# A change to a kernel

A Trainium2 kernel in raw Bass. Each change is traced through the code before it is run; then its result is given, and at the end why.

## The inputs

From the reference program:

~~~python
D_MODEL = 1024
BATCH = 1
SEQ = 256
DEPTH = 2
DEC_BATCH = 8
DEC_SEQ = 8
PAST_LEN = 2048
PAGE_SIZE = 128
ROPE_THETA = 500000.0
RMS_EPS = 1e-6
Q_BLOCK = 128
D_FF = 2816
H_A = 8
DH_A = 64
W_A = H_A * DH_A
LORA_W = 32
LORA_A = 32
LORA_G = 96
GN_EPS = 64e-5
A_COLS = 3 * W_A + LORA_W + LORA_A + LORA_G
H_B = 8
DH_B = 64
W_B = H_B * DH_B
DILATED_GROUPS = ((128, 1), (512, 4), (2048, 16))
N_GROUPS_B = len(DILATED_GROUPS)
WIN_MAX = max(w for w, _ in DILATED_GROUPS)
ROT_B = DH_B // 4
B_COLS = (N_GROUPS_B + 2) * W_B
H_C = 8
DNOPE = 64
DROPE = 32
DV = 64
Q_LORA = 384
KV_LORA = 256
W_C = H_C * DV
C_COLS = Q_LORA + KV_LORA + DROPE
N_BRANCH = 3
GATE_COLS = N_BRANCH * D_MODEL
IN_COLS = A_COLS + B_COLS + C_COLS + GATE_COLS
kernel_name = 'hybrid_rwkv7_dilated_mla_decode_step'
~~~

The reference program's inputs, by name, type and shape:

~~~text
x_prompt: float32 [1, 256, 1024]
x_sample: float32 [8, 8, 1024]
cache_mla_ckv: float32 [2, 160, 128, 256]
cache_mla_krope: float32 [2, 160, 128, 32]
cache_swa_k: float32 [2, 8, 2048, 8, 64]
cache_swa_v: float32 [2, 8, 2048, 8, 64]
state_rwkv_wkv: float32 [2, 8, 8, 64, 64]
state_rwkv_shift: float32 [2, 8, 1696]
page_table: int32 [8, 16]
w_in: float32 [2, 1024, 8000]
b_gate: float32 [2, 3072]
w_branch_a: float32 [2, 512, 1024]
w_branch_b: float32 [2, 512, 1024]
w_branch_c: float32 [2, 512, 1024]
w_out: float32 [2, 1024, 1024]
a_mu: float32 [2, 1696]
a_w0: float32 [2, 512]
a_w2: float32 [2, 32, 512]
a_a0: float32 [2, 512]
a_a2: float32 [2, 32, 512]
a_g2: float32 [2, 96, 512]
a_kk: float32 [2, 512]
a_ka: float32 [2, 512]
a_rk: float32 [2, 8, 64]
a_ln_w: float32 [2, 512]
a_ln_b: float32 [2, 512]
c_q_norm: float32 [2, 384]
c_q_up: float32 [2, 384, 768]
c_kv_norm: float32 [2, 256]
c_kv_up: float32 [2, 256, 1024]
f1_wg: float32 [2, 1024, 2816]
f1_wu: float32 [2, 1024, 2816]
f1_wd: float32 [2, 2816, 1024]
f2_wg: float32 [2, 1024, 2816]
f2_wu: float32 [2, 1024, 2816]
f2_wd: float32 [2, 2816, 1024]
n_f1_pre: float32 [2, 1024]
n_f1_post: float32 [2, 1024]
n_mix_pre: float32 [2, 1024]
n_mix_post: float32 [2, 1024]
n_f2_pre: float32 [2, 1024]
n_f2_post: float32 [2, 1024]
~~~

## The kernel

This version passes the check below. Parts that the changes do not touch are left out, as marked.

~~~python
from contextlib import ExitStack
import numpy as np
import concourse.bass as bass
from concourse import mybir
F32 = mybir.dt.float32
I32 = mybir.dt.int32
ALU = mybir.AluOpType
ACT = mybir.ActivationFunctionType
AX = mybir.AxisListType.X
P = 128
D_MODEL, DEPTH, D_FF = 1024, 2, 2816
SEQ, NB, TS, PAST, PAGE, N_POOL = 256, 8, 8, 2048, 128, 160
NS = NB * TS
T = SEQ + NS
KD, KF = D_MODEL // P, D_FF // P
H, DH = 8, 64
W_A = H * DH
A_COLS, B_COLS, C_COLS = 3 * W_A + 160, 5 * W_A, 672
Q_LORA, KV_LORA, DROPE, DNOPE = 384, 256, 32, 64
CB, CC, CG = A_COLS, A_COLS + B_COLS, A_COLS + B_COLS + C_COLS
ROT, N_PAGES = 8, PAST // PAGE
# ... lines 22 to 24 left out
TOK_TILES = [(0, 0, P), (1, P, P), (2, SEQ, NS)]
# ... lines 26 to 52 left out
        at, w = CONST[name]
# ... lines 54 to 65 left out
    for tag, half in (("b", ROT), ("c", DROPE // 2)):
# ... lines 67 to 114 left out
ROOTS = {t: i + 1 for i, t in enumerate(("f1_pre", "f1_post", "mix_pre", "kk", "y", "mix_post", "f2_pre", "f2_post"))}
NORMS = {t: i + 1 for i, t in enumerate(("f1_pre", "f1_post", "mix_pre", "mix_post", "f2_pre", "f2_post"))}
PRES = {t: i + 1 for i, t in enumerate(("f1_pre", "mix_pre", "f2_pre"))}
FFN0, DOWN0, PROMPT0 = {"f1": 0, "f2": KF}, {"f1": 0, "mix": KD, "f2": 2 * KD}, {"swp": 0, "mlp": 2 * H}
NSLOT = 3
# ... lines 120 to 126 stand in the diff
SWK, SWV = SW_TILES * W_A, SW_TILES * W_A
def weight_units(io):
    out = []
    def cols(w, k, c0, c1):
        return lambda l: w[bass.ds(l, 1), :, c0:c1].rearrange("a (k p) n -> p (a k) n", p=P), k, c1 - c0
# ... lines 132 to 138 left out
    for u, (c0, c1) in enumerate([(0, 512), (512, 1024), (1024, 1536), (1536, 1696)]):
        out.append((("pa", u), [cols(io["w_in"], KD, c0, c1)]))
    for u, (c0, c1) in enumerate([(CC, CC + 512), (CC + 512, CG)] + [(CB + 512 * i, CB + 512 * i + 512) for i in range(5)]):
        out.append((("pbc", u), [cols(io["w_in"], KD, c0, c1)]))
# ... lines 143 to 147 left out
        out.append((("wo", u), [cols(io["w_out"], KD, 512 * u, 512 * u + 512)]))
    ffn("f2")
    return out
# ... lines 151 to 157 stand in the diff
    return slot, before
STEPS = (
    "G", "L", "a_ready", "bonus_in", "bonus_ss", "br_ev", "brm", "ckvT",
    "ckvT_ev", "cqT", "dTT", "down_d", "down_y", "exps", "ffn_a", "ffn_gu", "ffn_sg", "g_ev", "g_ready", "gate",
    "h", "hs", "kk0", "kk_max", "kk_sq", "kk_ss", "kt_T", "kt_act", "kt_dve", "kvT", "kvT_ev", "latent_ms",
    "latent_root", "lora_g", "lora_wa", "lt_T", "lt_act", "lt_dve", "masked", "prods", "q_ev", "series", "state", "t_ev", "vb", "x2_ev", "xp", "y_out", "logs", "mixed", "ml_PT", "ml_done",
    "ml_exp", "ml_mm", "ml_nm", "ml_oT", "ml_olT", "ml_osb", "ml_own", "ml_div", "ml_p", "ml_prep", "ml_pt", "ml_pv", "ml_s", "ml_yc",
    "norm_sums", "normed", "pa", "pa_zeroed", "pam", "pbc_ev", "pbc_mm", "pgm", "prompt_T", "prompt_e",
    "prompt_mm", "prompt_nm", "prompt_o", "prompt_ol", "prompt_olev", "prompt_p", "prompt_pt", "prompt_s",
    "prompt_y", "q_rope", "q_rows", "qcT", "qcT_ev", "qkT", "qk_ev", "ql", "ql_ev", "qrow_ev", "rhs_ev", "solved", "roots", "rows", "rows_ready", "rwkv_done", "squared", "streams", "sw_PT", "sw_e", "sw_masked",
# ... lines 168 to 170 left out
def build(nc, io):
    SCB, SCC = DH ** -0.5, (DNOPE + DROPE) ** -0.5
    with ExitStack() as ctx:
# ... lines 174 to 181 left out
        kvn = sb("kvn", KV_LORA)
        ya, yb, yc_flat = [sb(n, 4 * T)[:, :] for n in ("ya", "yb", "yc")]
        ya, yb, yc = [v.rearrange("p (k t) -> p k t", k=4) for v in (ya, yb, yc_flat)]
        lora = sb("lora", 2 * W_A)
        sml = sb("sml", 16)
        big = sb("big", 7680)
        ring = sb("ring", NSLOT * SLOT)
        reg = sb("reg", 17408)
# ... lines 190 to 192 left out
        ps = ctx.enter_context(nc.psum_tensor("ps", [P, 8, 512], F32))
        def C(name, rows=P):
            at, w = CONST[name]
            return cst[0:rows, at:at + w]
        def pp(name, m, rows=P):
            return par[0:rows, PAR[name][0] + m:PAR[name][0] + m + 1]
        def cut(buf, at, a, b, rows=P):
            return buf[0:rows, at:at + a * b].rearrange("p (a b) -> p a b", a=a)
        ident, ones, onesblk = C("ident"), C("ones"), C("onesblk")
# ... lines 202 to 207 stand in the diff
        mt = cut(reg, 4096, KD, T)
        pa = cut(reg, 9696, NAT, PADT)
        xs = cut(big, 0, NAT, T)
        th, sgd = big[:, 7040:7040 + T], big[:, 7360:7360 + T]
        shin, lastT = cut(yc_flat, 0, NAT, NB), cut(yc_flat, 112, NAT, 9)
        R_ = [cut(reg, 9696 + 1280 * i, 4, T) for i in range(6)]
        B_ = [cut(big, 4480 + 1280 * i, 4, T) for i in range(2)]
        S_ = [R_[2], B_[0], R_[4], R_[1], B_[1], yb, R_[0], R_[3], ya, R_[5]]
        ZR = reg[:, 9696:9696 + 2560].rearrange("p (z m t) -> p z m t", z=2, m=4)
        Hsam, Hp, ZHT = cut(big, 0, 4, NB * DH), cut(big, 2048, 4, DH), cut(big, 2304, 4, CHUNK)
        XA = big[:, 3840:4864].rearrange("p (k m x c) -> p k m x c", k=2, m=4, x=2)
        Xo = big[:, 4864:5632].rearrange("p (i m c) -> p i m c", i=3, m=4)
        Gs, X4, RHS, U, RH = [cut(big, 5632 + 256 * i, 4, CHUNK) for i in range(5)]
        UV = big[:, 3840:5888].rearrange("p (i x b v) -> p i x b v", i=2, x=2, b=NB)
        VB = [cut(ring, 8192 + 512 * i, 8, CHUNK) for i in range(2)]
        KDr = [cut(ring, 9216 + 256 * i, 4, CHUNK) for i in range(2)]
        RB = [cut(ring, 9728 + 256 * i, 4, CHUNK) for i in range(2)]
        KKRK = [cut(ring, 10240 + 512 * i, 4, 2 * CHUNK) for i in range(2)]
        TTT = [ring[:, 11264 + 512 * i:11776 + 512 * i].rearrange("p (m x c) -> p m x c", m=4, x=2) for i in range(2)]
        PBc = cut(reg, 0, 3, C_COLS)
        PBq = cut(reg, 2016, 3, 2048)
# ... lines 229 to 235 stand in the diff
        OLp = [cut(ring, 10904 + 256 * i, 2, P) for i in range(2)]
        Kw = cut(big, 0, SW_TILES, W_A)
        Vw = [cut(ring, 5120 * i, SW_TILES, W_A) for i in range(2)]
        Qbd = reg[:, 14816:14816 + 1536].rearrange("p (b g c n) -> p b g c n", b=NB, g=3, c=4)
        Sw = [reg[:, 4064 + SW_COLS * i:4064 + SW_COLS * (i + 1)] for i in range(2)]
        KTw = [cut(big, 5120, 4, 512), cut(reg, 2016, 4, 512)]
        PTw = cut(ring, 10240, SW_TILES, P)
        Ow = big[:, 7168:7168 + P]
        PnF = big[:, 7296:7296 + NS]
        PTn = big[0:NS, 7360:7360 + P]
# ... lines 246 to 251 left out
        ckvT = cut(reg, 16448, 3, T)
# ... lines 253 to 269 left out
        s_dve = sem("vector_step")
        s_par, s_sml, s_out = sem("params_in"), sem("small_in"), sem("rows_out")
        s_slot = [sem(f"weights_in_{i}") for i in range(NSLOT)]
# ... lines 273 to 278 left out
        S = {n: sem(n) for n in STEPS}
        per_layer = [s_dve, s_par, s_sml, s_out, s_state, s_wkv, s_shin, s_shout] + s_vw + s_kw + s_slot + list(S.values())
        units = weight_units(io)
        slot_of, before = weight_slots(units)
# ... lines 283 to 293 left out
        def wslot(name, k, n, at=0):
# ... lines 295 to 309 left out
        def states_out(sp, l):
            sp.wait_ge(S["state"], 5)
            for r in range(2):
                half = slice(64 * r, 64 * r + 64)
                sp.dma_start(lay(io["o_wkv_p"], l).rearrange("a p (m r) v -> p r (a m) v", r=2)[:, r], Hp[half]).then_inc(s_wkv, 16)
                sp.dma_start(lay(io["o_wkv_s"], l)[:, r].rearrange("a p n v -> p (a n) v"), Hsam[half]).then_inc(s_wkv, 16)
# ... lines 316 to 321 stand in the diff
                if name.startswith("swa"):
                    for b in range(NB):
# ... lines 324 to 328 left out
            def window(cache, b, part):
                src = lay(cache, l)[:, b].rearrange("a (p r) n -> p (a r) n", r=16)
                if part < 2:
# ... lines 332 to 360 left out
        def _(sp):
# ... lines 362 to 366 left out
            with sp.Fori(0, DEPTH) as l:
                sp.dma_start(par[:, :], lay(io["params"], l).rearrange("a p n -> p (a n)")).then_inc(s_par, 16)
                sp.dma_start(kvn[:, :], lay(io["c_kv_norm"], l).rearrange("a n -> (a n)").partition_broadcast(P)).then_inc(s_par, 16)
# ... lines 370 to 405 left out
        def _(pool):
            with pool.Fori(0, DEPTH) as l:
# ... lines 408 to 421 left out
                for b in range(NB):
# ... lines 423 to 432 left out
                    for half in range(2):
                        pool.indirect_dma_start(out=KRc[b % 4][half].rearrange("p n c -> p (n c)"), out_offset=None, in_=src, in_offset=rows_of(1 + half)).then_inc(s_kr[b % 4], 16)
# ... lines 435 to 437 left out
        def _(pe):
            pe.wait_ge(s_once, ONCE)
            def mm(out, lhsT, rhs, first=True, last=True):
                return pe.matmul(out, lhsT, rhs, start=first, stop=last, skip_group_check=True)
            def tr(out, in_, rows=P):
                return pe.transpose(out, in_, ident[0:rows, 0:rows])
# ... lines 444 to 494 left out
            def fill(count):
                for n in range(filled[0], min(filled[0] + count, 21 * KD)):
                    filled[0] = n + 1
                    unit, k = n // KD, n % KD
                    u, (_, t0, rows) = ("pbc", unit // 3), TOK_TILES[unit % 3]
                    cols = 160 if u[1] == 1 else 512
                    if k == 0:
                        pe.wait_ge(*landed(u))
                        if unit >= 2:
                            pe.wait_ge(S["pbc_ev"], unit - 1)
                    q = mm(ps[0:rows, 6 + unit % 2, 0:cols], h[:, k, t0:t0 + rows], wslot(u, KD, cols)[:, k, :], k == 0, k == KD - 1)
                    if k == KD - 1:
                        q.then_inc(S["pbc_mm"], 1)
            def rwkv():
# ... lines 509 to 533 left out
                for r in range(6):
# ... lines 535 to 543 left out
                    fill(FILL_STEP)
# ... lines 545 to 548 left out
                    fill(FILL_STEP)
                    if r < 5:
                        blocks(r)
                    fill(FILL_STEP)
# ... lines 553 to 570 stand in the diff
            unit = C("ist")
            def each(f):
                for m in range(4):
# ... lines 574 to 612 left out
            def rhs(g):
# ... lines 614 to 616 left out
                pe.wait_ge(S["state"], g)
# ... lines 618 to 624 left out
            def sample_rhs(g):
                pe.wait_ge(s_state, 32)
                pe.wait_ge(S["state"], g)
# ... lines 628 to 668 left out
            def sample_states():
                for m in range(4):
# ... lines 671 to 674 left out
                    for R in (slice(0, 64), slice(64, 128)):
                        q = mm(ps[R, m, :], KDr[0][R, m], ve[R], False, True)
# ... lines 677 to 697 stand in the diff
                    if n >= 2:
                        pe.wait_ge(S["prompt_s"], n - 1)
                    for g in range(3):
                        col = (n % 2) * 1024 + g * 256
                        o = ps[:, col // 512, col % 512:col % 512 + (t + 1) * P]
                        q = mm(o, qT[r0:r0 + 64, 4 * g + hd // 2, t * P:t * P + P], kT[r0:r0 + 64, hd // 2, 0:(t + 1) * P])
                    q.then_inc(S["prompt_mm"], 1)
                def values(n):
                    hd = n % H
                    pe.wait_ge(S["prompt_pt"], n + 1)
                    if n >= 2:
                        pe.wait_ge(S["prompt_y"], n - 1)
                    r0 = 64 * (hd % 2)
                    for i in range(n // H + 1):
                        q = mm(ps[r0:r0 + 64, 6 + n % 2, 0:P], PBv[:, i, hd * 64:hd * 64 + 64], PTp[n % 2][:, i, :], i == 0, i == n // H)
                    q.then_inc(S["prompt_o"], 1)
                scores(0)
                scores(1)
                for n in range(17):
                    if n + 2 < 16:
                        scores(n + 2)
                    if n < 16:
                        pe.wait_ge(S["prompt_p"], n + 1)
                        for i in range(n // H + 1):
                            q = tr(ps[:, 4 + n % 2, i * P:i * P + P], Pc[n % 2][:, i * P:i * P + P])
                        q.then_inc(S["prompt_T"], 1)
                    if n:
# ... lines 725 to 730 stand in the diff
                    for c in range(4):
                        if c >= 2:
# ... lines 733 to 735 left out
                        for t in range(SW_PARTS[part]):
                            q = tr(ps[:, 4 + c % 2, t * P:t * P + P], Kw[:, 4 * part + t, c * P:c * P + P])
# ... lines 738 to 743 stand in the diff
                    pe.wait_ge(S["kt_dve"], n + 1)
                    kt, nt = KTw[n % 2], SW_PARTS[part]
                    tail = lambda c, a: kt[:, c, 0:nt * P].rearrange("p (t k) -> p t k", t=nt)[:, :, a:P]
                    o = lambda c, bank, at, w: ps[32 * c:32 * c + 2 * TS, bank, at:at + w]
                    if part < 2:
                        for c in range(4):
                            mm(o(c, part, 0, 512), Qbd[:, b, 2, c, :], kt[:, c, :])
                        for c in range(4):
                            mm(o(c, 2, P * part, P), Qbd[:, b, 1, c, :], tail(c, 96))
# ... lines 753 to 789 left out
                def by_channel(b):
                    pe.wait_ge(S["sw_own"], b + 1)
                    tr(ps[:, 7, P:2 * P], Ow).then_inc(S["sw_y"], 1)
                transposes(0)
                for n in range(3 * NB + 6):
                    b, part = n // 3, n % 3
# ... lines 796 to 839 left out
            def ml_prompt():
                pe.wait_ge(S["ml_prep"], 1)
                def scores(n):
# ... lines 843 to 849 left out
                    mm(o, qcT[64:96, hd, t * P:t * P + P], ckvT[64:96, 2, 0:w], False, True).then_inc(S["prompt_mm"], 1)
# ... lines 851 to 882 left out
            def ml_sample():
# ... lines 884 to 904 left out
                def scores(n):
# ... lines 906 to 920 left out
                    if a == 1:
# ... lines 922 to 927 left out
                        mm(o, QRz[64:96, 2, b, :], ckvT[64:96, 2, tk], False, True).then_inc(S["ml_s"], 1)
# ... lines 929 to 940 left out
                def values(b):
# ... lines 942 to 946 left out
                    mm(o(0), PTl, PBc[0:NS, 2, Q_LORA:Q_LORA + KV_LORA], False, True).then_inc(S["ml_pv"], 1)
# ... lines 948 to 1023 left out
        def _(act):
            act.wait_ge(s_once, ONCE)
            def root(tag, v, src, eps=None):
                act.activation(v, src, ACT.Ln, **({} if eps is None else {"bias": C("eps")[:, eps:eps + 1]})).then_inc(S["logs"], 1)
                act.wait_ge(S["logs"], ROOTS[tag])
                act.activation(v, v, ACT.Exp, scale=-0.5).then_inc(S["roots"], 1)
# ... lines 1030 to 1034 left out
            def square_x(tag, f=None):
                if not f:
                    logs_table()
                for k in range(KD):
                    if f:
                        act.wait_ge(S["x_" + f], k + 1)
                    act.activation(sqb[:, k, :], x[:, k, :], ACT.Square, scale=D_MODEL ** -0.5).then_inc(S["squared"], 1)
                norm(tag)
            def down(f, half):
                logs_table()
                for m in range(KD):
                    act.wait_ge(S["down_d"], DOWN0[f] + m + 1)
                    act.activation(yt[:, m, :], ps[:, m % 4, 0:T], ACT.Copy, scale=pp(f + "_post", m))
                    act.activation(h[:, m, :], ps[:, m % 4, 0:T], ACT.Square, scale=D_MODEL ** -0.5 / half).then_inc(S["down_y"], 1)
# ... lines 1049 to 1056 left out
            def rwkv():
                act.wait_ge(s_par, 16 * 5)
                act.wait_ge(S["pa_zeroed"], 1)
                for m, (_, rows) in enumerate(A_TILES):
                    act.wait_ge(S["pam"], m + 1)
                    act.activation(pa[0:rows, m, 1:1 + SEQ], ps[0:rows, m % 6, 0:SEQ], ACT.Copy)
                    act.activation(pa[0:rows, m, 1 + SEQ:].rearrange("p (b j) -> p b j", b=NB)[:, :, 1:], ps[0:rows, m % 6, SEQ:T].rearrange("p (b j) -> p b j", b=NB), ACT.Copy).then_inc(S["pa"], 1)
# ... lines 1064 to 1067 left out
                act.activation(S_[9], S_[8], ACT.Square).then_inc(S["kk_sq"], 1)
                rows_out(FILL[0] // KD)
                for m in range(4):
                    act.wait_ge(S["lora_wa"], m + 1)
                    act.activation(S_[0][:, m, :], ps[:, 2 * m % 6, 0:T], ACT.Sigmoid, bias=pp("a_w0", m))
                    act.activation(S_[1][:, m, :], ps[:, (2 * m + 1) % 6, 0:T], ACT.Sigmoid, bias=pp("a_a0", m)).then_inc(S["a_ready"], 1)
# ... lines 1074 to 1076 left out
                act.activation(S_[2], ps[:, 2:6, 0:T], ACT.Copy).then_inc(S["g_ready"], 1)
# ... lines 1078 to 1080 left out
                act.activation(S_[6], S_[4], ACT.Exp)
                act.activation(S_[7], S_[3], ACT.Exp, scale=-1.0).then_inc(S["exps"], 1)
                act.wait_ge(S["kk_max"], 1)
                root("kk", S_[9], S_[9])
                rows_out(sum(FILL[:4]) // KD)
                rows_out(sum(FILL) // KD)
                for r in range(6):
                    g = r - 1
                    if r < 5:
                        if r >= 2:
# ... lines 1091 to 1096 stand in the diff
                    if 1 <= r < 5:
                        act.wait_ge(S["y"], g + 1)
                        act.activation(S_[8][:, :, g * CHUNK:(g + 1) * CHUNK], ps[:, 4, 256:512].rearrange("p (m t) -> p m t", m=4), ACT.Copy).then_inc(S["y_out"], 1)
                    if r < 5:
                        rows_out(projected(r, 3))
                    if r < 4:
                        for i in range(3):
                            act.wait_ge(S["G"], 3 * r + i + 1)
                            act.activation(Gs.rearrange("p m c -> p (m c)"), ps[:, 0, 0:256], ACT.Copy).then_inc(S["g_ev"], 1)
                            rows_out(projected(r, 5 + 2 * i))
                act.wait_ge(S["zh"], 1)
                both = ps[:, 4, :].rearrange("p (m b z j) -> p z (m b) j", m=4, b=NB, z=2)
# ... lines 1109 to 1119 stand in the diff
                    projected_out[0] = n + 1
                    u, (i, _, rows) = n // 3, TOK_TILES[n % 3]
                    act.wait_ge(S["pbc_mm"], n + 1)
# ... lines 1123 to 1140 stand in the diff
                    scores = Sp[n % 2][:, :, 0:(n // H + 1) * P]
                    act.activation(scores, scores, ACT.Exp, scale=SCB, bias=sml[:, 2 + n % 2:3 + n % 2], accum_out=sml[:, 4 + n % 2:5 + n % 2]).then_inc(S["prompt_e"], 1)
            def sw_sample():
                def keys_out(n):
                    w = P * SW_PARTS[n % 3]
                    for c in range(3):
                        act.wait_ge(S["kt_T"], 4 * n + c + 1)
# ... lines 1148 to 1153 stand in the diff
                    if n + 1 < 3 * NB:
                        keys_out(n + 1)
                    if n % 3 == 0 and n:
                        b = n // 3 - 1
                        act.wait_ge(S["sw_nm"], b + 1)
                        act.activation(Sw[b % 2], Sw[b % 2], ACT.Exp, scale=SCB, bias=sml[:, 2:3], accum_out=sml[:, 4:5]).then_inc(S["sw_e"], 1)
            def latent_prep():
                act.wait_ge(S["q_rows"], 1)
                n = 0
                for i, _, rows in TOK_TILES:
                    for j in range(2):
                        act.activation(qrow[0:rows, i, j * 384:j * 384 + 384], ps[0:rows, n, 0:384], ACT.Copy).then_inc(S["qrow_ev"], 1)
                        n += 1
                for hd in range(H):
                    act.wait_ge(S["qcT"], hd + 1)
                    act.activation(qcT[0:96, hd, :], ps[0:96, hd % 4, 0:T], ACT.Copy).then_inc(S["qcT_ev"], 1)
                for n in range(16):
# ... lines 1171 to 1173 left out
                    act.activation(QL[:, c, :, TS * hd:TS * hd + TS], ps[:, 4 + n % 4, SEQ:T].rearrange("p (b j) -> p b j", b=NB), ACT.Copy).then_inc(S["ql_ev"], 1)
            def ml_prompt():
                for n in range(16):
                    act.wait_ge(S["prompt_nm"], 2 * H + n + 1)
                    scores = Sp[n % 2][:, 0, 0:(n // H + 1) * P]
                    act.activation(scores, scores, ACT.Exp, scale=SCC, bias=sml[:, 2 + n % 2:3 + n % 2], accum_out=sml[:, 4 + n % 2:5 + n % 2]).then_inc(S["prompt_e"], 1)
            def ml_sample():
                def pages_out(n):
# ... lines 1182 to 1185 left out
                    for e in range(first + first % 2, first + 5 - a, 2):
                        act.wait_ge(S["lt_T"], e + 1)
                        act.activation(evicted(n, e), ps[:, 4, :], ACT.Copy).then_inc(S["lt_act"], 1)
                pages_out(0)
                for n in range(2 * NB + 3):
                    b, a = n // 2, n % 2
                    if a == 0 and b >= 2:
                        act.wait_ge(S["ml_pv"], b - 1)
                        act.activation(Osb, ps[:, 7, 0:KV_LORA], ACT.Copy).then_inc(S["ml_osb"], 1)
                    if n + 1 < 2 * NB:
                        pages_out(n + 1)
                    if a == 0 and 1 <= b <= NB:
# ... lines 1198 to 1202 left out
                        act.activation(Pown, Pown, ACT.Exp, scale=SCC, bias=sml[0:NS, 4:5], accum_out=sml[0:NS, 10:11]).then_inc(S["ml_exp"], 1)
# ... lines 1204 to 1224 left out
        def _(dve):
            dve.wait_ge(s_once, ONCE)
            dve.tensor_scalar(pidf[:, 0:NB], ptab[:, :], 8.0, C("pdiv"), ALU.mult, ALU.add).then_inc(s_index, 1)
# ... lines 1228 to 1233 left out
            def link(ins):
                chain[0] += 1
                ins.then_inc(s_dve, 1)
                dve.wait_ge(s_dve, chain[0])
            def root(tag):
                dve.wait_ge(S["roots"], ROOTS[tag])
# ... lines 1240 to 1244 left out
            def post(tag, f):
# ... lines 1246 to 1252 left out
                for j in range(KD // 2):
# ... lines 1254 to 1257 left out
                    dve.tensor_tensor(x[:, 2 * j:2 * j + 2, :], x[:, 2 * j:2 * j + 2, :], yt[:, 2 * j:2 * j + 2, :], ALU.add).then_inc(S["x_" + f], 2)
# ... lines 1259 to 1267 left out
            def rwkv():
# ... lines 1269 to 1299 left out
                dve.tensor_tensor(S_[4], S_[3], S_[0], ALU.subtract).then_inc(S["L"], 1)
                dve.wait_ge(S["L"], 1)
                dve.wait_ge(S["kk_ss"], 1)
                dve.tensor_scalar(S_[9], ps[:, 0:4, 0:T], 1e-24, None, ALU.max).then_inc(S["kk_max"], 1)
# ... lines 1304 to 1321 left out
                dve.tensor_tensor(S_[9], ps[:, 0:4, 0:T], v, ALU.mult).then_inc(S["streams"], 1)
                dve.wait_ge(S["streams"], 1)
                link(dve.memset(Hp, 0.0))
                for r in range(6):
# ... lines 1326 to 1336 left out
                    if 1 <= r < 5:
                        state(g)
                    if r < 5:
                        inverses(r)
                sample_states()
# ... lines 1342 to 1351 stand in the diff
                link(dve.tensor_tensor(Y, Y, S_[9], ALU.add))
                dve.tensor_tensor(ya, Y, S_[2], ALU.mult).then_inc(S["rwkv_done"], 1)
# ... lines 1354 to 1374 left out
            def series(g):
# ... lines 1376 to 1378 left out
                for i in range(2):
# ... lines 1380 to 1382 left out
                    q = dve.tensor_tensor(Q, cube[:, :, 0:3:2], Q, ALU.add)
                q.then_inc(S["q_ev"], 1)
                dve.wait_ge(S["q_ev"], g + 1)
            def inverses(g):
                W = TTT[g % 2]
                for i, bank in enumerate((2, 1, 3, 2) if g < 4 else (2,)):
                    if i:
                        dve.wait_ge(S["dTT"], 3 * g + i)
                    else:
# ... lines 1392 to 1397 stand in the diff
            def u_out(g):
                dve.wait_ge(S["solved"], 2 * g + 2)
                dve.tensor_scalar(U, quarter(4 if g == 4 else 5, 0), -1.0, None, ALU.mult).then_inc(S["u_ev"], 1)
                dve.wait_ge(S["u_ev"], g + 1)
            def state(g):
                dve.wait_ge(S["h"], g + 1)
                link(dve.tensor_tensor(Hp, quarter(5, 256), Hp, ALU.add))
                el = S_[5][:, :, (g + 1) * CHUNK - 1:(g + 1) * CHUNK].to_broadcast([P, 4, DH])
                dve.tensor_tensor(Hp, Hp, el, ALU.mult).then_inc(S["state"], 1)
                dve.wait_ge(S["state"], g + 1)
            def sample_states():
# ... lines 1409 to 1417 left out
                dve.tensor_tensor(S_[8][:, :, SEQ:T], quarter(5, 256), RH, ALU.add).then_inc(S["y_out"], 1)
# ... lines 1419 to 1426 left out
                q.then_inc(S["state"], 1)
                dve.wait_ge(S["state"], 5)
            def rope(v, heads, half, cos, sin, tmp):
                rows = v.shape[0]
                a, b = v[:, :, 0:half], v[:, :, half:2 * half]
                cos, sin = [c.unsqueeze(1).to_broadcast([rows, heads, half]) for c in (cos, sin)]
                n = heads * half
                t = [tmp[0:rows, i * n:i * n + n].rearrange("p (h d) -> p h d", h=heads) for i in range(4)]
                dve.tensor_tensor(t[0], a, cos, ALU.mult)
                dve.tensor_tensor(t[1], b, sin, ALU.mult)
                dve.tensor_tensor(t[2], b, cos, ALU.mult)
# ... lines 1438 to 1465 stand in the diff
                dve.wait_ge(S["prompt_s"], base + n + 1)
                dve.tensor_scalar(sml[:, 2 + i:3 + i], sml[:, i:i + 1], -(SCB if tag == "swp" else SCC), None, ALU.mult).then_inc(S["prompt_nm"], 1)
# ... lines 1468 to 1514 left out
            def sw_sample():
# ... lines 1516 to 1530 left out
                def masked(b):
                    Sb = Sw[b % 2]
                    dve.wait_ge(S["sw_mm"], 3 * b + 3)
                    dve.tensor_tensor_reduce(Sb, ps[:, 0:4, :].rearrange("p b k -> p (b k)")[:, 0:SW_COLS], C("sws"), 1.0, NEG,
                                             ALU.add, ALU.max, sml[:, 0:1]).then_inc(S["sw_masked"], 1)
                    dve.wait_ge(S["sw_masked"], b + 1)
                    dve.tensor_scalar(sml[:, 2:3], sml[:, 0:1], -SCB, None, ALU.mult).then_inc(S["sw_nm"], 1)
                    dve.wait_ge(S["sw_nm"], b + 1)
                def groups(b):
                    Sb = Sw[b % 2]
                    part = lambda at, t, w: Sb[:, at:at + t * w].rearrange("p (t k) -> p t k", t=t)
# ... lines 1542 to 1551 left out
                    dve.tensor_tensor(o, o, own[:, 2], ALU.add).then_inc(S["sw_p"], 1)
# ... lines 1553 to 1560 left out
                def divided(b):
                    dve.wait_ge(S["sw_pv"], b + 1)
                    dve.tensor_scalar(Ow, ps[:, 7, 0:P], sml[:, 6 + b % 2:7 + b % 2], None, ALU.mult).then_inc(S["sw_own"], 1)
# ... lines 1564 to 1573 left out
                for n in range(3 * NB + 6):
                    b, part = n // 3, n % 3
# ... lines 1576 to 1590 left out
            def latent_prep():
# ... lines 1592 to 1600 left out
                for i, _, rows in TOK_TILES:
                    v = qrow[0:rows, i, :].rearrange("p (h d) -> p h d", h=H)[:, :, DNOPE:]
                    rope(v, H, DROPE // 2, C("cosc")[0:rows, 16 * i:16 * i + 16], C("sinc")[0:rows, 16 * i:16 * i + 16], rt2).then_inc(S["q_rope"], 1)
# ... lines 1604 to 1613 left out
            def ml_sample():
# ... lines 1615 to 1622 left out
                def own_scores(b):
                    dve.wait_ge(S["ml_s"], b + 1)
                    dve.tensor_tensor(Pown, ps[0:NS, 7, 256:256 + TS], C("mls", NS), ALU.add).then_inc(S["ml_own"], 1)
                    dve.wait_ge(S["ml_own"], b + 1)
                def maximum(b):
# ... lines 1628 to 1633 left out
                    dve.tensor_scalar(sml[NS:P, 4:5], sml[0:NS, 3:4], -SCC, None, ALU.mult).then_inc(S["ml_nm"], 1)
# ... lines 1635 to 1641 left out
                def divisor(b):
# ... lines 1643 to 1646 left out
                    dve.tensor_scalar(Div[b % 2], C("ist"), sml[:, 12:13], None, ALU.mult).then_inc(S["ml_div"], 1)
# ... lines 1648 to 1677 left out
            def mix():
                for n in range(24):
# ... lines 1680 to 1684 left out
                    else:
                        link(dve.tensor_tensor(gates[:, n, :], ps[:, m, 0:T], gates[:, n, :], ALU.mult))
                        dve.tensor_tensor(mt[:, m, :], gates[:, n, :], mt[:, m, :], ALU.add).then_inc(S["br_ev"], 1)
                        dve.wait_ge(S["br_ev"], n + 1)
                post("mix_post", "mix")
            with dve.Fori(0, DEPTH) as l:
                dve.wait_ge(s_par, 16 * 5)
                dve.tensor_copy(pidx[:, :], pidf[:, :]).then_inc(S["pages_ready"], 1)
                dve.wait_ge(S["pages_ready"], 1)
                dve.tensor_scalar(pidf[:, 0:NB], pidf[:, 0:NB], float(8 * N_POOL), None, ALU.add)
# ... lines 1695 to 1701 stand in the diff
                prompt_attention("mlp", yc, True)
                ml_sample()
# ... lines 1704 to 1709 left out
_OUT = {"yT": (P, KD, T), "o_ckv_p": (DEPTH, 1, SEQ, KV_LORA), "o_ckv_s": (DEPTH, NB, TS, KV_LORA),
        "o_krope_p": (DEPTH, 1, SEQ, DROPE), "o_krope_s": (DEPTH, NB, TS, DROPE),
# ... lines 1712 to 1720 left out
        for m, (c0, rows) in enumerate(tiles):
# ... lines 1722 to 1750 left out
    rows = np.concatenate([o["o_shift"][:, :n, m] for m, (_, n) in enumerate(A_TILES)], axis=1)
# ... lines 1752 to 1759 left out
~~~

## The check

Each version is built for the chip and then run in the instruction-level simulator with its race detector on. The run must end, and the outputs must be finite and agree with the reference within bounds. A version can fail by a data race, a semaphore race, a deadlock, NaN or inf, wrong values, a read of memory that it has not written, or a refusal by the build. The simulator fills memory that was never written with NaN and refuses most reads of bytes that still belong to an earlier tile. The race detector takes semaphore waits and drains, with what follows from them, as order. Queue order serves between TensorE's matmuls and transposes, except in the row-tile case below; on another engine it does not order a compute instruction's write after an earlier compute instruction's read, whatever the distance. It also counts as data races, when nothing orders them, two engines on one PSUM bank and 32-partition quadrant, reads included; two matmuls from different row tiles of one tiling mode into one bank and quadrant; and two Pool instructions in which different Q7 cores both read or both write the same 16 partitions, the cores being counted from each operand's start partition. A wait on an engine's compute instruction covers its earlier compute instructions. Most reads of SBUF or PSUM bytes last written under another tensor's name are refused, padding included.

## Change 1, to the kernel above

~~~diff
--- before.py
+++ after.py
@@ -120,7 +120,7 @@
 N_ROWS_OUT = 16 * (4 + 2 * NB + 2)
 ONCE = 16 * (2 + 8)
 SLOT = 4096
-FILL = (8, 8, 8, 16, 16)
+FILL = (8, 8, 8, 16, 24)
 FILL_STEP = 2
 def projected(r, step):
     return min(21, (sum(FILL) + FILL_STEP * (10 * min(r, 4) + 4 * (r == 5) + step + 1)) // KD)
@@ -151,7 +151,7 @@
 def weight_slots(units):
     slot, last, before = [], {}, []
     for i, (name, _) in enumerate(units):
-        at = name[1] % 2 if name[0] == "pbc" else i % NSLOT
+        at = (2, 0, 1, 0, 1, 0, 1)[name[1]] if name[0] == "pbc" else i % NSLOT
         before.append(last.get(at))
         slot.append(at)
         last[at] = i
@@ -202,6 +202,7 @@
         act_t = cut(big, 0, KF, T)
         sqb = cut(big, 0, KD, T)
         yt = cut(reg, 0, KD, T)
+        y_sq, y_root = cut(big, 5120, 4, T), cut(big, 6400, 4, T)
         sg2 = cut(reg, 2560, 2, T)
         rstd = reg[:, 3200:3200 + T]
         gates = cut(big, 0, 24, T)
@@ -229,7 +230,7 @@
         PBv = cut(reg, 8160, 3, W_A)
         qT = cut(reg, 9696, 12, T)
         kT = cut(reg, 13536, 4, T)
-        rt = reg[:, 14816:14816 + 1024]
+        rt = yc_flat[:, 256:256 + 1024]
         Sp = [ring[:, 8344 + 768 * i:9112 + 768 * i].rearrange("p (g k) -> p g k", g=3) for i in range(2)]
         Pc = [ring[:, 9880 + 256 * i:10136 + 256 * i] for i in range(2)]
         PTp = [cut(ring, 10392 + 256 * i, 2, P) for i in range(2)]
@@ -316,6 +317,7 @@
             sp.wait_ge(s_wkv, 16 * 4)
         def attention_sync(sp, l):
             sp.wait_ge(S["rows_ready"], 3)
+            sp.wait_ge(S["pbc_ev"], 21)
             for name, src in (("swa_k", PBq[:, :, 1536:2048]), ("swa_v", PBv), ("ckv", PBc[:, :, Q_LORA:Q_LORA + KV_LORA]),
                               ("krope", PBc[:, :, Q_LORA + KV_LORA:C_COLS])):
                 sp.dma_start(lay(io[f"o_{name}_p"], l).rearrange("a b (t p) n -> p (a b t) n", p=P), src[:, 0:2, :]).then_inc(s_out, 16)
@@ -553,18 +555,12 @@
                     if r < 4:
                         levels(r)
                 sample_states()
-                Y = S_[8]
+                fill(21 * KD)
                 pe.wait_ge(S["y_out"], 5)
-                pe.wait_ge(S["state"], 5)
-                for m in range(4):
-                    q = mm(ps[:, m, 0:T], onesblk, Y[:, m, :])
+                pe.wait_ge(S["pbc_ev"], 21)
+                for m in range(4):
+                    q = mm(ps[:, 4 + m, 0:T], onesblk, S_[8][:, m, :])
                 q.then_inc(S["y_mean"], 1)
-                fill(2 * KD)
-                pe.wait_ge(S["y_sq"], 1)
-                for m in range(4):
-                    q = mm(ps[:, 2 + m, 0:T], onesblk, S_[0][:, m, :])
-                q.then_inc(S["y_var"], 1)
-                fill(21 * KD)
             ZT, RqT, bdT, kdT, vT = S_[6], S_[3], S_[0], S_[7], xs[:, 8:12]
             chunk = lambda g: slice(g * CHUNK, (g + 1) * CHUNK)
             col = lambda m, w=CHUNK, at=0: slice(at + w * m, at + w * m + CHUNK)
@@ -677,21 +673,20 @@
                     q.then_inc(S["hs"], 1)
             def bc_proj():
                 pe.wait_ge(S["rows_ready"], 3)
-                n = 0
+                pe.wait_ge(S["state"], 5)
                 for c in range(16):
+                    if c == 12:
+                        pe.wait_ge(S["y_sq"], 1)
+                        for m in range(4):
+                            q = mm(ps[:, 4 + m, 0:T], onesblk, y_sq[:, m, :])
+                        q.then_inc(S["y_var"], 1)
                     if c >= 4:
                         pe.wait_ge(S["qk_ev"], c - 3)
                     for i, t0, rows in TOK_TILES:
                         q = tr(ps[:, c % 4, t0:t0 + rows], PBq[0:rows, i, c * P:c * P + P], rows)
                     q.then_inc(S["qkT"], 1)
+            def sw_prompt():
                 pe.wait_ge(S["qk_ev"], 16)
-                for j, c0 in enumerate((Q_LORA, Q_LORA + P, C_COLS - 96)):
-                    w = 96 if j == 2 else P
-                    for i, t0, rows in TOK_TILES:
-                        q = tr(ps[0:w, j, t0:t0 + rows], PBc[0:rows, i, c0:c0 + w], rows)
-                q.then_inc(S["ckvT"], 1)
-            def sw_prompt():
-                pe.wait_ge(S["ckvT_ev"], 1)
                 def scores(n):
                     t, hd = n // H, n % H
                     r0 = 64 * (hd % 2)
@@ -725,6 +720,11 @@
                         values(n - 1)
             def sw_sample():
                 pe.wait_ge(S["prompt_y"], 16)
+                for j, c0 in enumerate((Q_LORA, Q_LORA + P, C_COLS - 96)):
+                    w = 96 if j == 2 else P
+                    for i, t0, rows in TOK_TILES:
+                        q = tr(ps[0:w, j, t0:t0 + rows], PBc[0:rows, i, c0:c0 + w], rows)
+                q.then_inc(S["ckvT"], 1)
                 def transposes(n):
                     b, part = n // 3, n % 3
                     pe.wait_ge(s_kw[part], 16 * (b + 1))
@@ -738,6 +738,8 @@
                         q.then_inc(S["kt_T"], 1)
                 def scores(n):
                     b, part = n // 3, n % 3
+                    if n == 0:
+                        pe.wait_ge(S["ckvT_ev"], 1)
                     if part == 0 and b:
                         pe.wait_ge(S["sw_masked"], b)
                     pe.wait_ge(S["kt_act"], 3 * n + 3)
@@ -1091,6 +1093,8 @@
                             act.wait_ge(S["h"], r - 1)
                         act.wait_ge(S["rows"], r + 1)
                         act.activation(VB[r % 2].rearrange("p m c -> p (m c)"), ps[:, 0, :], ACT.Copy).then_inc(S["vb"], 1)
+                        if r == 1:
+                            latent_roots()
                         rows_out(projected(r, 0))
                         act.wait_ge(S["series"], 3 * r + 1)
                         act.activation(XA[:, 1].rearrange("p m x c -> p (m x c)"), ps[:, 0, :], ACT.Copy).then_inc(S["x2_ev"], 1)
@@ -1109,11 +1113,6 @@
                 act.activation(ZHT.rearrange("p m (b j) -> p (m b) j", b=NB), both[:, 0], ACT.Copy)
                 act.activation(RH.rearrange("p m (b j) -> p (m b) j", b=NB), both[:, 1], ACT.Copy).then_inc(S["zh_ev"], 1)
                 rows_out(projected(5, 3))
-                act.wait_ge(S["y_centred"], 1)
-                act.activation(S_[0], S_[8], ACT.Square, scale=DH ** -0.5).then_inc(S["y_sq"], 1)
-                rows_out(min(21, projected(5, 3) + 2))
-                act.wait_ge(S["y_var"], 1)
-                root("y", S_[1], ps[:, 2:6, 0:T], 2)
             projected_out = [0]
             def rows_out(upto):
                 for n in range(projected_out[0], upto):
@@ -1123,18 +1122,22 @@
                     dst = (PBc[0:rows, i, 0:512] if u == 0 else PBc[0:rows, i, 512:672] if u == 1 else
                            PBv[0:rows, i, :] if u == 6 else PBq[0:rows, i, (u - 2) * 512:(u - 1) * 512])
                     act.activation(dst, ps[0:rows, 6 + n % 2, 0:160 if u == 1 else 512], ACT.Copy).then_inc(S["pbc_ev"], 1)
-            def bc_proj():
-                rows_out(21)
+            def latent_roots():
                 act.wait_ge(S["latent_ms"], 6)
                 act.activation(sml[:, 8:14], sml[:, 8:14], ACT.Ln).then_inc(S["latent_root"], 1)
                 act.wait_ge(S["latent_root"], 1)
                 act.activation(sml[:, 8:14], sml[:, 8:14], ACT.Exp, scale=-0.5).then_inc(S["latent_root"], 1)
+            def bc_proj():
+                rows_out(21)
                 for c in range(16):
+                    if c == 8:
+                        act.wait_ge(S["y_centred"], 1)
+                        act.activation(y_sq, S_[8], ACT.Square, scale=DH ** -0.5).then_inc(S["y_sq"], 1)
+                    if c == 12:
+                        act.wait_ge(S["y_var"], 1)
+                        root("y", y_root, ps[:, 4:8, 0:T], 2)
                     act.wait_ge(S["qkT"], c + 1)
                     act.activation(qT[:, c, :] if c < 12 else kT[:, c - 12, :], ps[:, c % 4, 0:T], ACT.Copy).then_inc(S["qk_ev"], 1)
-                act.wait_ge(S["ckvT"], 1)
-                act.activation(ckvT[:, 0:2, :], ps[:, 0:2, 0:T], ACT.Copy)
-                act.activation(ckvT[0:96, 2, :], ps[0:96, 2, 0:T], ACT.Copy).then_inc(S["ckvT_ev"], 1)
             def sw_prompt():
                 for n in range(16):
                     act.wait_ge(S["prompt_nm"], n + 1)
@@ -1148,6 +1151,9 @@
                         if n >= 2:
                             act.wait_ge(S["sw_mm"], n - 1)
                         act.activation(KTw[n % 2][:, c, 0:w], ps[:, 4 + c % 2, 0:w], ACT.Copy).then_inc(S["kt_act"], 1)
+                act.wait_ge(S["ckvT"], 1)
+                act.activation(ckvT[:, 0:2, :], ps[:, 0:2, 0:T], ACT.Copy)
+                act.activation(ckvT[0:96, 2, :], ps[0:96, 2, 0:T], ACT.Copy).then_inc(S["ckvT_ev"], 1)
                 act.wait_ge(s_out, N_ROWS_OUT)
                 keys_out(0)
                 for n in range(3 * NB + 1):
@@ -1342,10 +1348,10 @@
                 Y = S_[8]
                 dve.wait_ge(S["y_mean"], 1)
                 dve.wait_ge(S["y_out"], 5)
-                dve.scalar_tensor_tensor(out=Y, in0=ps[:, 0:4, 0:T], scalar=-1.0 / DH, in1=Y, op0=ALU.mult, op1=ALU.add).then_inc(S["y_centred"], 1)
+                dve.scalar_tensor_tensor(out=Y, in0=ps[:, 4:8, 0:T], scalar=-1.0 / DH, in1=Y, op0=ALU.mult, op1=ALU.add).then_inc(S["y_centred"], 1)
                 dve.wait_ge(S["y_centred"], 1)
                 dve.wait_ge(S["roots"], ROOTS["y"])
-                link(dve.tensor_tensor(Y, Y, S_[1], ALU.mult))
+                link(dve.tensor_tensor(Y, Y, y_root, ALU.mult))
                 for m in range(4):
                     q = dve.tensor_scalar(Y[:, m, :], Y[:, m, :], pp("a_ln_w", m), pp("a_ln_b", m), ALU.mult, ALU.add)
                 link(q)
@@ -1392,6 +1398,16 @@
                         dve.wait_ge(S["series"], 3 * g + 3)
                     dve.tensor_tensor(W, pair(bank), W, ALU.add).then_inc(S["t_ev"], 1)
                     dve.wait_ge(S["t_ev"], 4 * g + i + 1)
+                    if g == 0 and i:
+                        latent_squares(i - 1)
+                    if g == 1 and i:
+                        latent_rows(i - 1)
+                    if g == 2 and i:
+                        row_rope(i - 1, 0)
+                    if g == 3 and i > 1:
+                        row_rope(i - 2, 1)
+                    if g == 4:
+                        row_rope(2, 1)
             def rhs_out(g):
                 dve.wait_ge(S["solved"], 2 * g + 1)
                 dve.tensor_copy(RHS, quarter(5 if g == 4 else 4, 0)).then_inc(S["rhs_ev"], 1)
@@ -1438,28 +1454,35 @@
                 link(dve.tensor_tensor(t[3], a, sin, ALU.mult))
                 dve.tensor_tensor(a, t[0], t[1], ALU.subtract)
                 return dve.tensor_tensor(b, t[2], t[3], ALU.add)
-            def bc_rows():
-                link(dve.memset(sml[:, 8:14], 1.0))
-                parts = ((0, Q_LORA), (Q_LORA, KV_LORA))
-                for i, _, rows in TOK_TILES:
-                    dve.wait_ge(S["pbc_ev"], 3 + i + 1)
-                    for j, (c0, w) in enumerate(parts):
-                        part, ms = PBc[0:rows, i, c0:c0 + w], sml[0:rows, 8 + 2 * i + j:9 + 2 * i + j]
-                        link(dve.tensor_tensor_reduce(rt[0:rows, 0:w], part, part, 1.0, 0.0, ALU.mult, ALU.add, ms))
-                        dve.tensor_scalar(ms, ms, 1.0 / w, 1e-6, ALU.mult, ALU.add).then_inc(S["latent_ms"], 1)
-                        dve.wait_ge(S["latent_ms"], 2 * i + j + 1)
+            parts = ((0, Q_LORA), (Q_LORA, KV_LORA))
+            def latent_squares(i):
+                rows = TOK_TILES[i][2]
+                if i == 0:
+                    link(dve.memset(sml[:, 8:14], 1.0))
+                dve.wait_ge(S["pbc_ev"], 3 + i + 1)
+                for j, (c0, w) in enumerate(parts):
+                    part, ms = PBc[0:rows, i, c0:c0 + w], sml[0:rows, 8 + 2 * i + j:9 + 2 * i + j]
+                    link(dve.tensor_tensor_reduce(rt[0:rows, 0:w], part, part, 1.0, 0.0, ALU.mult, ALU.add, ms))
+                    dve.tensor_scalar(ms, ms, 1.0 / w, 1e-6, ALU.mult, ALU.add).then_inc(S["latent_ms"], 1)
+                    dve.wait_ge(S["latent_ms"], 2 * i + j + 1)
+            def latent_rows(i):
+                rows = TOK_TILES[i][2]
                 dve.wait_ge(S["latent_root"], 2)
-                for i, _, rows in TOK_TILES:
-                    q_part, kv_part = [PBc[0:rows, i, c0:c0 + w] for c0, w in parts]
-                    link(dve.tensor_scalar(q_part, q_part, sml[0:rows, 8 + 2 * i:9 + 2 * i], None, ALU.mult))
-                    link(dve.scalar_tensor_tensor(out=kv_part, in0=kv_part, scalar=sml[0:rows, 9 + 2 * i:10 + 2 * i], in1=kvn[0:rows, :], op0=ALU.mult, op1=ALU.mult))
-                    link(rope(PBc[0:rows, i:i + 1, Q_LORA + KV_LORA:], 1, DROPE // 2, C("cosc")[0:rows, 16 * i:16 * i + 16],
-                              C("sinc")[0:rows, 16 * i:16 * i + 16], rt))
-                dve.wait_ge(S["pbc_ev"], 21)
-                for i, _, rows in TOK_TILES:
-                    rope(PBq[0:rows, i, :].rearrange("p (h d) -> p h d", h=32), 32, ROT, C("cosb")[0:rows, 8 * i:8 * i + 8],
-                         C("sinb")[0:rows, 8 * i:8 * i + 8], rt).then_inc(S["rows_ready"], 1)
+                q_part, kv_part = [PBc[0:rows, i, c0:c0 + w] for c0, w in parts]
+                dve.tensor_scalar(q_part, q_part, sml[0:rows, 8 + 2 * i:9 + 2 * i], None, ALU.mult)
+                dve.scalar_tensor_tensor(out=kv_part, in0=kv_part, scalar=sml[0:rows, 9 + 2 * i:10 + 2 * i], in1=kvn[0:rows, :], op0=ALU.mult, op1=ALU.mult)
+                link(rope(PBc[0:rows, i:i + 1, Q_LORA + KV_LORA:], 1, DROPE // 2, C("cosc")[0:rows, 16 * i:16 * i + 16],
+                          C("sinc")[0:rows, 16 * i:16 * i + 16], rt))
+            def row_rope(i, half):
+                rows = TOK_TILES[i][2]
+                dve.wait_ge(S["pbc_ev"], 9 + 6 * half + i + 1)
+                q = rope(PBq[0:rows, i, 1024 * half:1024 * half + 1024].rearrange("p (h d) -> p h d", h=16), 16, ROT,
+                         C("cosb")[0:rows, 8 * i:8 * i + 8], C("sinb")[0:rows, 8 * i:8 * i + 8], rt)
+                if half:
+                    q.then_inc(S["rows_ready"], 1)
                     dve.wait_ge(S["rows_ready"], i + 1)
+                else:
+                    link(q)
             def softmax_in(tag, n, src, mask, scores):
                 i, base = n % 2, PROMPT0[tag]
                 dve.tensor_tensor_reduce(scores, src, mask, 1.0, NEG, ALU.add, ALU.max, sml[:, i:i + 1]).then_inc(S["prompt_s"], 1)
@@ -1695,7 +1718,6 @@
                 link(dve.tensor_scalar(pidf[:, NB:], pidf[:, NB:], float(16 * N_POOL), None, ALU.add))
                 ffn("f1")
                 rwkv()
-                bc_rows()
                 prompt_attention("swp", yb, False)
                 sw_sample()
                 latent_prep()
~~~

### Trace

1. The hunks in order.
- FILL[4] goes from 16 to 24, so sum(FILL) goes from 56 to 64. This shifts `projected`.
- pbc weights: u0 moves to slot 2, and u1..u6 alternate 0,1,0,1,0,1.
- New `y_sq` at big 5120..6400 and `y_root` at big 6400..7680.
- `rt` moves from reg 14816 to yc_flat 256..1280.
- SP also waits `pbc_ev` 21.
- PE: y_mean goes to banks 4..7 after all the fills. y_var moves into `bc_proj` at c=12, also banks 4..7. The ckvT transposes move to the start of `sw_sample`.
- ACT: `latent_roots` at r=1, y square at c=8, root y at c=12, ckvT eviction in `sw_sample`.
- DVE: y_centred reads banks 4..7 and uses y_root. `bc_rows` is split into `latent_squares`, `latent_rows` and `row_rope` inside `inverses`, and two links are dropped.

2. Does the fill arithmetic still hold? The offset grows by 8 matmuls, exactly one unit, so the phase inside a unit is unchanged. Before the loop FILL[4] covers units 5, 6, 7. Unit 7 starts on `pbc_ev` 6. ACT does `rows_out(5)` and then `rows_out(8)`, whose sixth eviction needs only `pbc_mm` 6. In r=0, unit 10 starts at matmul 80 and needs `pbc_ev` 9; `projected(0,3)` = 72//8 = 9 provides it. The end: `projected(5,3)` = (64+96)//8 = 20; PE then runs `fill(21 * KD)` and ACT `rows_out(21)`. No cycle.

3. Slot 2 is ring 8192..12288, which holds VB, KDr, RB, KKRK and TTT. Can u0 still be needed when they are written? u0 is read by units 0..2, matmuls 0..23 = FILL[:3]. ACT's `rows_out(sum(FILL)//KD)`, before the loop, waits `pbc_mm` 8, so VB is safe. For the DVE scratch, ACT takes units up to 5 right after root kk, which suggests those fills sit early, but the exact PE lines are left out. `before` is recomputed from the new slots, so each slot's reload follows its real predecessor. The special gates for later units are left out.

4. DVE pieces, are their data there? `latent_squares(i)` waits `pbc_ev` 4+i, so unit 3+i (u=1) is present, and u0 with it. g=0 with i=1,2,3 gives 0,1,2, and `latent_ms` runs 1..6. ACT at r=1 waits `latent_ms` 6 after `vb` 2; DVE produces it inside `inverses(0)`, whose ACT inputs from r=0 are already issued. g=1: `latent_rows` waits `latent_root` 2, given before ACT asks for series 4.

5. `row_rope(i, 0)` waits 10+i, unit 9+i (u=3), covering columns 0..1023 from u=2,3. Half 1 waits 16+i, unit 15+i (u=5), covering 1024..2047. g=2 gives (0..2, 0). g=3 with i=2,3 gives (0,1) and (1,1). g=4 gives (2,1). So `rows_ready` counts 1,2,3. Availability: `projected(2,0)` = 106//8 = 13 ≥ 12. For g=3 i=2 the need is 16, and `projected(3,3)` = 132//8 = 16, evicted after y 3, which hangs on the earlier `u_out(2)`. For i=3 the need is 17, and `projected(3,5)` = 136//8 = 17; `t_ev` was already raised before the wait. g=4 needs 18, and `projected(4,0)` = 146//8 = 18. Each wait is met.

6. Same-engine hazards on DVE. A write after a read of `rt` needs a semaphore. The reduce is linked; each rope ends in `link(q)`, `link(rope(...))` or a `rows_ready` wait. Inside rope, `link` on t[3] covers the reads of a and b before they are overwritten. Dropped links: q_part, kv_part and the rope touch columns 0..383, 384..639 and 640..671, disjoint, and `link(rope` completes all three. That is enough.

7. `rt` space: shin ends at 14*8 = 112 and lastT at 112+126 = 238, below 256. A 16-head rope takes 4*128 = 512 columns, the reduce 384. ya and yb, which are S_[8] and S_[5], are separate buffers. No collision with shift DMAs.

8. y_mean on banks 4..7. Banks 6,7: PE waits `pbc_ev` 21, so ACT has finished. Banks 4,5: the last shown DVE read is `quarter(5, 256)`, which raises `y_out` to 5, waited. ACT's bank 4 copy raises zh_ev, on which the sample chain through ZHT depends. Dropping `state` 5 here matters only for banks 0..3, where hs lies; `bc_proj` waits `state` 5 before its transposes. Covered.

9. y_var overwrites 4..7 while DVE may read them? PE waits `y_sq` 1; ACT raises it after `y_centred`, the DVE read's completion. Circularity: ACT c=8 needs y_centred, which needs y_mean, issued before `bc_proj`. PE c=12 needs y_sq, then sends y_var before c=12's transposes; ACT c=12 waits y_var first and then `qkT` 13. It runs through. ROOTS["y"]=5 still follows kk.

10. What do the early qT/kT writes destroy? qT is reg 9696..13536 = R0,R1,R2 (S_[6], S_[3], S_[0]); kT is R3 (S_[7]). The DVE tail runs concurrently and reads S_[8]=ya, y_root, S_[9]=R5 and S_[2]=R4. None overlaps; moving y_sq and y_root out of S_[0] and S_[1] is what makes this safe. PE readers of R0..R3 precede the transposes and are covered by `qkT`.

11. Of the rwkv buffers, y_sq and y_root lie over UV, Xo, Gs, X4, RHS, U, RH, th, sgd, S_[1] and S_[4]. The Square follows y_centred, which follows y_mean, a completion covering every PE read in the sample phase; DVE's read of RH completes at `y_out` 5. Kw is big 0..5120 if SW_TILES is 10, as the neighbours at 5120 indicate, so window DMAs stop where y_sq starts. KTw[0], big 5120..7168, is first written after `ckvT`, which follows `prompt_y` 16 and thus the DVE tail.

12. `rows_ready` 3 no longer means rwkv is over. SP: the added `pbc_ev` 21 covers PBv and the weights under Vw, and since that unit is filled after PE's `sample_states`, it covers PE's scratch reads too. `states_out` waits `state` 5. Whether Pool or a window load takes `rows_ready` alone as its gate is in lines left out.

13. ckvT later: PE waits `prompt_y` 16, so prompt scores in banks 0..2 have been read and the row-tile matmuls there have completed. `scores(0)` waits `ckvT_ev` 1, while `transposes` use banks 4,5. ckvT, reg 16448..17408, lies over S_[9], already consumed by then. ACT evicts ckvT before `keys_out(0)`, and PE issues ckvT before `transposes(0)`, so the orders agree. Its first printed users are the latent passes, later.

14. `sw_prompt` now waits `qk_ev` 16: banks 0..3 are evicted, and ACT's root y read of banks 4..7 lies before that increment. Operand kinds are unchanged: one PSUM input in `scalar_tensor_tensor`, fp32 throughout.

15. Weighing. No printed line yields a fault. The riskiest new access is qT/kT being written while DVE finishes rwkv; it is closed by `pe.wait_ge(S["rows_ready"], 3)`, which follows DVE's last accesses to R0..R3, together with y_sq in big. The residual risk is a hidden gate on `rows_ready`, which would show as a data race. The forecast is a pass.

Verdict before the run: it passes the check (chance of passing: 80 in 100).

### Result

The version passed the check. It also gave the right result on a Trainium2 chip.

## Why change 1 passed

A near version failed with a data race:

~~~text
RaceCondition: Single-core race (core 0)
WRITE(reg) without proper synchronization with prior op READ(reg) which is DVE instruction #383, but this WRITE is only synchronized with DVE instructions through #377.
Prior Instruction I-8990 : DVE TensorTensor wait:S[vector_step]>=108 out=[dt.float32@ya_set:[[1280, 128], [1, 1280]]] in=[dt.float32@ya_set:[[1280, 128], [1, 1280]], dt.float32@reg_set+16096:[[17408, 128], [1, 1280]]] op=AluOpType.add  update:S[vector_step]++1
Current Instruction I-7626 : ACT Activation wait:S[ckvT]>=1 out=[dt.float32@reg_set+16448:[[17408, 128], [1, 640]]] in=[dt.float32@ps_set:[[4096, 128], [512, 2], [1, 320]], 0, 1, 0] func=ActivationFunctionType.Copy 
~~~

From that version to this one (the hunks that bear on the fault; one other is left out):

~~~diff
--- before.py
+++ after.py
@@ -686,12 +686,6 @@
                         q = tr(ps[:, c % 4, t0:t0 + rows], PBq[0:rows, i, c * P:c * P + P], rows)
                     q.then_inc(S["qkT"], 1)
+            def sw_prompt():
                 pe.wait_ge(S["qk_ev"], 16)
-                for j, c0 in enumerate((Q_LORA, Q_LORA + P, C_COLS - 96)):
-                    w = 96 if j == 2 else P
-                    for i, t0, rows in TOK_TILES:
-                        q = tr(ps[0:w, j, t0:t0 + rows], PBc[0:rows, i, c0:c0 + w], rows)
-                q.then_inc(S["ckvT"], 1)
-            def sw_prompt():
-                pe.wait_ge(S["ckvT_ev"], 1)
                 def scores(n):
                     t, hd = n // H, n % H
@@ -727,4 +721,9 @@
             def sw_sample():
                 pe.wait_ge(S["prompt_y"], 16)
+                for j, c0 in enumerate((Q_LORA, Q_LORA + P, C_COLS - 96)):
+                    w = 96 if j == 2 else P
+                    for i, t0, rows in TOK_TILES:
+                        q = tr(ps[0:w, j, t0:t0 + rows], PBc[0:rows, i, c0:c0 + w], rows)
+                q.then_inc(S["ckvT"], 1)
                 def transposes(n):
                     b, part = n // 3, n % 3
@@ -1138,7 +1139,4 @@
                     act.wait_ge(S["qkT"], c + 1)
                     act.activation(qT[:, c, :] if c < 12 else kT[:, c - 12, :], ps[:, c % 4, 0:T], ACT.Copy).then_inc(S["qk_ev"], 1)
-                act.wait_ge(S["ckvT"], 1)
-                act.activation(ckvT[:, 0:2, :], ps[:, 0:2, 0:T], ACT.Copy)
-                act.activation(ckvT[0:96, 2, :], ps[0:96, 2, 0:T], ACT.Copy).then_inc(S["ckvT_ev"], 1)
             def sw_prompt():
                 for n in range(16):
@@ -1154,4 +1152,7 @@
                             act.wait_ge(S["sw_mm"], n - 1)
                         act.activation(KTw[n % 2][:, c, 0:w], ps[:, 4 + c % 2, 0:w], ACT.Copy).then_inc(S["kt_act"], 1)
+                act.wait_ge(S["ckvT"], 1)
+                act.activation(ckvT[:, 0:2, :], ps[:, 0:2, 0:T], ACT.Copy)
+                act.activation(ckvT[0:96, 2, :], ps[0:96, 2, 0:T], ACT.Copy).then_inc(S["ckvT_ev"], 1)
                 act.wait_ge(s_out, N_ROWS_OUT)
                 keys_out(0)
~~~

ckvT is `cut(reg, 16448, 3, T)`, columns 16448 to 17408. It lies over `S_[9]`, which is `R_[5]`, columns 16096 to 17376. DVE still reads `S_[9]` late in the rwkv tail, in `link(dve.tensor_tensor(Y, Y, S_[9], ALU.add))`.

The near version transposed and evicted ckvT at the end of `bc_proj`, behind `qk_ev` 16 only. That orders ACT after the `y_centred` step but not after the later add. The message names this pair: the DVE add reading `reg_set+16096`, #383, against the ACT Copy to `reg_set+16448`, ordered only through #377. The rule comes from the check's statement: the race detector takes semaphore waits and drains, with what follows from them, as order.

In this version PE starts the ckvT transposes after `pe.wait_ge(S["prompt_y"], 16)`, and ACT copies after `act.wait_ge(S["ckvT"], 1)`. The printed chain already suffices: PE's prompt `scores` wait for `prompt_s`, which DVE increments in `softmax_in`, after `rwkv()` in its program. A wait on an engine's compute instruction covers its earlier compute instructions.

The kernel before the change copied ckvT equally early, but there `bc_rows()` ran after `rwkv()` and supplied `rows_ready` 3, so the add was already covered. Moving the row work into `inverses` removed that cover.

The trace in hindsight. The forecast was right. Step 13 met the deciding overlap, "lies over S_[9], already consumed by then", but cited no line for the consumption; step 11 supplies it with `prompt_y` 16 "and thus the DVE tail". Step 15 ranked qT/kT as riskiest instead.

Step 10 is false in part: "moving y_sq and y_root out of S_[0] and S_[1] is what makes this safe". Only `S_[0]` (`R_[2]`) lies under qT; `S_[1]` is `B_[0]`, big 4480 to 5760, outside qT and kT.

Steps 3, 8 and 12 rested partly on left-out lines; step 7 on an unprinted NAT, step 11 on a guessed SW_TILES. The pass settles for the simulator the doubt about hidden gates on `rows_ready`; the result also reports a correct chip run.

To carry over. When work that raised a semaphore is moved ahead of other work on its engine, recheck every wait that relied on it for cover. Here, list each buffer that shares columns with a later write and find the wait that covers its last reader.
